# A change to a kernel

A Trainium2 kernel in raw Bass. Each change is traced through the code before it is run; then its result is given, and at the end why.

## The inputs

From the reference program:

~~~python
D_MODEL = 1024
BATCH = 1
SEQ = 512
DEPTH = 2
N_MIXERS = 2
N_HEADS = 16
HEAD_DIM = D_MODEL // N_HEADS
ATTN_WIDTH = N_HEADS * HEAD_DIM
Q_BLOCK = 128
POOL_WINDOWS = (2, 4, 8, 16)
N_POOL_GROUPS = len(POOL_WINDOWS)
POOL_GROUP_DIM = D_MODEL // N_POOL_GROUPS
D_FF = ((8 * D_MODEL // 3 + 255) // 256) * 256
N_ATTN_LAYERS = (DEPTH + 1) // 2
N_POOL_LAYERS = DEPTH // 2
EPS = 1e-6
kernel_name = "stickbreak_pool_interleaved_trunk"
_drawn_inputs = setup_inputs
def setup_inputs(seed: int = 0) -> dict:
    key = jax.random.key(seed)
    ks = jax.random.split(key, 12)
    f32 = jnp.float32
    x = jax.random.normal(ks[0], (BATCH, SEQ, D_MODEL), f32)
    mix_norm = 1.0 + 0.02 * jax.random.normal(ks[1], (DEPTH, D_MODEL), f32)
    ffn_norm = 1.0 + 0.02 * jax.random.normal(ks[2], (DEPTH, D_MODEL), f32)
    attn_w_qkv = jax.random.normal(ks[3], (N_ATTN_LAYERS, D_MODEL, 3 * ATTN_WIDTH), f32) * D_MODEL ** -0.5
    attn_q_norm = 1.0 + 0.02 * jax.random.normal(ks[4], (N_ATTN_LAYERS, HEAD_DIM), f32)
    attn_k_norm = 1.0 + 0.02 * jax.random.normal(ks[5], (N_ATTN_LAYERS, HEAD_DIM), f32)
    attn_w_o = jax.random.normal(ks[6], (N_ATTN_LAYERS, ATTN_WIDTH, D_MODEL), f32) * ATTN_WIDTH ** -0.5
    pool_w = jax.random.normal(ks[7], (N_POOL_LAYERS, N_POOL_GROUPS, POOL_GROUP_DIM, POOL_GROUP_DIM), f32) * POOL_GROUP_DIM ** -0.5
    pool_scale = 1.0 + 0.02 * jax.random.normal(ks[8], (N_POOL_LAYERS, D_MODEL), f32)
    ffn_w_gu = jax.random.normal(ks[9], (DEPTH, D_MODEL, 2 * D_FF), f32) * D_MODEL ** -0.5
    ffn_w_down = jax.random.normal(ks[10], (DEPTH, D_FF, D_MODEL), f32) * D_FF ** -0.5
    return {"x": x, "mix_norm": mix_norm, "ffn_norm": ffn_norm,
            "attn_w_qkv": attn_w_qkv, "attn_q_norm": attn_q_norm, "attn_k_norm": attn_k_norm,
            "attn_w_o": attn_w_o, "pool_w": pool_w, "pool_scale": pool_scale,
            "ffn_w_gu": ffn_w_gu, "ffn_w_down": ffn_w_down}
def setup_inputs(seed=0):
    import zlib
    import numpy as np
    out = dict(_drawn_inputs(seed))
    spreads = {}
    factors = {'mix_norm': 2.856,
     'ffn_norm': 3.239,
     'attn_q_norm': 8.0,
     'attn_k_norm': 8.0,
     'pool_scale': 5.133}
    for name, (base, spread) in spreads.items():
        noise = np.random.default_rng([zlib.crc32(name.encode()), seed]).standard_normal(out[name].shape)
        drawn = base * np.exp(spread * noise) if base else spread * noise
        out[name] = __import__('jax').numpy.asarray(drawn.astype(out[name].dtype))
    for name, factor in factors.items():
        out[name] = (out[name] * factor).astype(out[name].dtype)
    return out
~~~

## The kernel

This version passes the check below. Parts that the changes do not touch are left out, as marked.

~~~python
from contextlib import ExitStack
import numpy as np
import concourse.bass as bass
from concourse import mybir
F32, F32R, BF16, I32 = mybir.dt.float32, mybir.dt.float32r, mybir.dt.bfloat16, mybir.dt.int32
ALU, ACT = mybir.AluOpType, mybir.ActivationFunctionType
P = 128
D, SEQ, HEADS, HD = 1024, 512, 16, 64
DFF = 2816
EPS = 1e-6
KT = D // P
FT = DFF // P
QB = SEQ // P
PAIRS = HEADS // 2
WINDOWS = (2, 4, 8, 16)
PAD = max(WINDOWS)
UK = 8
DOWN_UNITS = ((0, 8), (8, 16), (16, FT))
MASKED = -1e30
ZOFF = (0, 512, 1024, 896)
ZW = tuple(SEQ - P * i for i in range(QB))
ZCOLS = sum(ZW)
USE_WO = PAIRS
USE_GU = (USE_WO + KT // 2, USE_WO + KT // 2 + FT + KT + 1)
USE_DOWN = (USE_GU[0] + FT, USE_GU[1] + FT)
USE_POOL = USE_DOWN[0] + KT
USE_DOWN2 = (PAIRS, PAIRS + KT)
RES_WO, RES_DOWN, RES_POOL = 0, (KT, 3 * KT), 2 * KT
V_MIX, V_FFN, V_SCALE, V_Q, V_K = 0, 2 * KT, 4 * KT, 5 * KT, 5 * KT + 1
def build(nc, x_in, vec_in, inv_in, wqkv, wo, wgu, wdown, wpool, out):
    ctx = ExitStack()
    def sb(name, shape, dt=F32, where=ctx):
        return where.enter_context(nc.sbuf_tensor(name, shape, dt))
    def sem(name):
        return ctx.enter_context(nc.semaphore(name))
    with ctx:
        X = sb("X", [P, KT, SEQ])
        HH = sb("HH", [P, KT, SEQ], F32R)
        HL = sb("HL", [P, KT, SEQ], F32R)
        RAW = [sb(f"RAW{s}", [P, UK * P]) for s in range(3)]
        WH = [sb(f"WH{s}", [P, UK * P], F32R) for s in range(3)]
        WL = [sb(f"WL{s}", [P, UK * P], F32R) for s in range(3)]
        R = sb("R", [P, SEQ])
        SQ = sb("SQ", [P, SEQ])
        SQSUM = sb("SQSUM", [P, SEQ])
        VEC = sb("VEC", [P, 5 * KT + 2])
        INV = sb("INV", [P, len(WINDOWS), 1, PAD])
        EPSC = sb("EPSC", [P, 1])
        ONES = sb("ONES", [P, P])
        PAIRONES = sb("PAIRONES", [P, P])
        IDENT = sb("IDENT", [P, P])
        IDENTB = sb("IDENTB", [P, P], BF16)
        MASKB = sb("MASKB", [P, P], BF16)
        TRIF = sb("TRIF", [P, P])
        NEGTRI = sb("NEGTRI", [P, P], F32R)
        NEGONES = sb("NEGONES", [P, P], F32R)
        with ExitStack() as start:
            XSQ = sb("XSQ", [P, KT, SEQ], where=start)
            HF0 = sb("HF0", [P, KT, SEQ], where=start)
        with ExitStack() as attn:
            OH = sb("OH", [P, PAIRS, SEQ], F32R, attn)
            OL = sb("OL", [P, PAIRS, SEQ], F32R, attn)
            QKF = [sb(f"{n}F", [P, SEQ], where=attn) for n in "QK"]
            QKH = [sb(f"{n}H", [P, SEQ], F32R, attn) for n in "QK"]
            QKL = [sb(f"{n}L", [P, SEQ], F32R, attn) for n in "QK"]
            VT = sb("VT", [P, SEQ], where=attn)
            VH = sb("VH", [P, QB, 4, HD], F32R, attn)
            VL = sb("VL", [P, QB, 4, HD], F32R, attn)
            RS = sb("RS", [P, SEQ], where=attn)
            E = [sb(f"E{h}", [P, ZCOLS], where=attn) for h in range(2)]
            SP = [sb(f"SP{h}", [P, ZCOLS], where=attn) for h in range(2)]
            AH = [sb(f"AH{h}", [P, ZCOLS], F32R, attn) for h in range(2)]
            AL = [sb(f"AL{h}", [P, ZCOLS], F32R, attn) for h in range(2)]
        with ExitStack() as ffn:
            FH = sb("FH", [P, FT, SEQ], F32R, ffn)
            FL = sb("FL", [P, FT, SEQ], F32R, ffn)
            G = sb("G", [P, SEQ], where=ffn)
            S = sb("S", [P, SEQ], where=ffn)
            U = sb("U", [P, SEQ], where=ffn)
            A = sb("A", [P, SEQ], where=ffn)
        Y = [G, S]
        with ExitStack() as pool_mix:
            HP = sb("HP", [P, KT, PAD + SEQ], where=pool_mix)
            WIN = [sb(f"WIN{i}", [P, 2, PAD + SEQ], where=pool_mix) for i in range(2)]
            WINP = [sb(f"WINP{i}", [P, 2, PAD + SEQ], where=pool_mix) for i in range(2)]
            PD = [sb(f"PD{i}", [P, 2, SEQ], where=pool_mix) for i in range(2)]
            W16 = sb("W16", [P, 2, PAD], where=pool_mix)
        PS = ctx.enter_context(nc.psum_tensor("PS", [P, 8 * 512], F32))
        def bank(b, n=1):
            return PS[:, b * 512:(b + n) * 512]
        def ref_order(row):
            return row.rearrange("p (r b) -> p b r", b=QB)
        def by_block(row):
            return row.rearrange("p (b r) -> p b r", b=QB)
        Z = [bank(0, 3)[:, 0:ZCOLS], bank(3, 3)[:, 0:ZCOLS]]
        PROJ, MISC = bank(6), bank(7)
        RES = [bank(6), bank(5)]
        GATE, UP = bank(0), bank(1)
        x_loaded = [sem(f"x_loaded{i}") for i in range(4)]
        vec_loaded, inv_loaded = sem("vec_loaded"), sem("inv_loaded")
# ... lines 101 to 103 left out
        unit_done = [sem(f"unit_done{s}") for s in range(3)]
        stored = [sem(f"stored{i}") for i in range(2)]
        made, const_ready, tri_ready, vzero = sem("made"), sem("const_ready"), sem("tri_ready"), sem("vzero")
        eps_ready, gain_ready, ones_ready = sem("eps_ready"), sem("gain_ready"), sem("ones_ready")
        xsq_done, stats_done, ln_done, r_ready = sem("xsq_done"), sem("stats_done"), sem("ln_done"), sem("r_ready")
        hf_done, hh_done, hl_done = sem("hf_done"), sem("hh_done"), sem("hl_done")
        sq_one, sqsum_done = sem("sq_one"), sem("sqsum_done")
        resid_done = sem("resid_done")
        proj_copied, qksq_done, norm_done = sem("proj_copied"), sem("qksq_done"), sem("norm_done")
        rs_done, qkn_done, qkh_done, qkl_done = sem("rs_done"), sem("qkn_done"), sem("qkh_done"), sem("qkl_done")
        misc_read = sem("misc_read")
        vt_done, vh_done = sem("vt_done"), sem("vh_done")
        z_done, abs_done, exp_done, l_done = sem("z_done"), sem("abs_done"), sem("exp_done"), sem("l_done")
        sp_done, sph_done, spl_done, tail_done = sem("sp_done"), sem("sph_done"), sem("spl_done"), sem("tail_done")
# ... lines 118 to 125 left out
        def _(sp):
            def load(slot, use, src, tiles=UK):
                if not (isinstance(use, int) and use == 0):
                    sp.wait_ge(lo_ready[slot], use)
                sp.dma_start(RAW[slot][:, 0:tiles * P], src).then_inc(raw_full[slot], 16)
            sp.dma_start(VEC[:], vec_in).then_inc(vec_loaded, 16)
            for i in range(4):
                sp.dma_start(X[:, 2 * i:2 * i + 2, :], x_in[:, 2 * i:2 * i + 2, :]).then_inc(x_loaded[i], 16)
            for j in range(3):
                load(j, 0, wqkv[0, j])
            sp.dma_start(INV[:], inv_in).then_inc(inv_loaded, 16)
            with sp.Fori(1, PAIRS) as n:
# ... lines 138 to 154 left out
        def _(pool):
            nc.gpsimd.memset(IDENT[:], 0.0).then_inc(made, 1)
            nc.gpsimd.memset(IDENTB[:], 0.0).then_inc(made, 1)
            nc.gpsimd.memset(MASKB[:], MASKED).then_inc(made, 1)
            nc.gpsimd.memset(TRIF[:], -1.0).then_inc(made, 1)
            nc.gpsimd.memset(PAIRONES[:], 0.0).then_inc(made, 1)
            pool.wait_ge(made, 5)
            for t in (IDENT, IDENTB):
                nc.gpsimd.affine_select(out=t[:], in_=t[:], compare_op=ALU.not_equal, fill=1.0, base=0,
                                        pattern=[[-1, P]], channel_multiplier=1).then_inc(const_ready, 1)
            nc.gpsimd.affine_select(out=MASKB[:], in_=MASKB[:], compare_op=ALU.is_ge, fill=0.0, base=0,
                                    pattern=[[-1, P]], channel_multiplier=1).then_inc(const_ready, 1)
            nc.gpsimd.affine_select(out=TRIF[:], in_=TRIF[:], compare_op=ALU.is_ge, fill=0.0, base=0,
                                    pattern=[[-1, P]], channel_multiplier=1).then_inc(const_ready, 1)
            for h in range(2):
                pool.wait_ge(const_ready, 4 + h)
                nc.gpsimd.memset(PAIRONES[h * HD:(h + 1) * HD, h * HD:(h + 1) * HD], 1.0).then_inc(const_ready, 1)
            pool.wait_ge(hl_done, KT)
            nc.gpsimd.memset(VH[:].bitcast(F32), 0.0).then_inc(vzero, 1)
            nc.gpsimd.memset(VL[:].bitcast(F32), 0.0).then_inc(vzero, 1)
            def qk_square(n, j):
                pool.wait_ge(proj_copied, 3 * n + (j + 1))
                if not (isinstance(n, int) and 2 * n + j == 0):
                    pool.wait_ge(norm_done, 2 * n + j)
                nc.gpsimd.tensor_tensor(SQ[:], QKF[j][:], QKF[j][:], ALU.mult).then_inc(qksq_done, 1)
            def qk_lo(n, j):
                pool.wait_ge(qkh_done, 2 * n + (j + 1))
                nc.gpsimd.tensor_tensor(QKL[j][:], QKF[j][:], QKH[j][:].bitcast(F32), ALU.subtract)\
                    .then_inc(qkl_done, 1)
            def qk_lane(n):
                qk_square(n, 0)
                qk_square(n, 1)
                qk_lo(n, 0)
                qk_lo(n, 1)
            qk_lane(0)
            with pool.Fori(1, PAIRS) as n:
                qk_lane(n)
            def square_sum(round_, first, tiles):
                if round_ == 0:
                    pool.wait_ge(norm_done, 2 * PAIRS)
                else:
                    pool.wait_ge(stats_done, round_ + 1)
                nc.gpsimd.memset(SQSUM[:], 0.0).then_inc(sqsum_done, 1)
                with pool.Fori(0, tiles) as c:
                    pool.wait_ge(sqsum_done, c + ((KT + 1) * round_ + 1))
                    pool.wait_ge(resid_done, c + (first + 1))
                    pool.wait_ge(vec_loaded, 16)
                    nc.gpsimd.tensor_tensor(SQ[:], X[:, c, :], X[:, c, :], ALU.mult).then_inc(sq_one, 1)
                    pool.wait_ge(sq_one, c + (KT * round_ + 1))
                    nc.gpsimd.tensor_tensor(SQSUM[:], SQSUM[:], SQ[:], ALU.add).then_inc(sqsum_done, 1)
            def ffn_mul(layer):
                with pool.Fori(0, FT) as f:
                    pool.wait_ge(s_done, f + (FT * layer + 1))
                    pool.wait_ge(u_done, f + (FT * layer + 1))
                    nc.gpsimd.tensor_tensor(A[:], U[:], S[:], ALU.mult).then_inc(a_done, 1)
# ... lines 210 to 229 left out
        def _(act):
            def hi(slot, use):
                act.wait_ge(raw_full[slot], 16 * use + 16)
                if not (isinstance(use, int) and use == 0):
                    act.wait_ge(unit_done[slot], use)
                nc.scalar.activation(WH[slot][:], RAW[slot][:], ACT.Copy).then_inc(hi_ready[slot], 1)
            def inverse_rms(src, n, round_):
                act.wait_ge(stats_done, round_ + 1)
                nc.scalar.activation(R[:], src, ACT.Ln, bias=EPSC[:], scale=1.0 / n).then_inc(ln_done, 1)
                act.wait_ge(ln_done, round_ + 1)
                nc.scalar.activation(R[:], R[:], ACT.Exp, scale=-0.5).then_inc(r_ready, 1)
            nc.scalar.preload_act_table_set("natural_log_exp_and_others")
            act.wait_ge(eps_ready, 1)
            for k in range(KT):
                act.wait_ge(x_loaded[k // 2], 16)
                nc.scalar.activation(XSQ[:, k, :], X[:, k, :], ACT.Square).then_inc(xsq_done, 1)
            act.wait_ge(const_ready, 6)
            nc.scalar.activation(NEGTRI[:], TRIF[:], ACT.Copy).then_inc(tri_ready, 1)
            hi(0, 0)
            inverse_rms(bank(0), D, 0)
            for k in range(KT):
                act.wait_ge(hf_done, k + 1)
                nc.scalar.activation(HH[:, k, :], HF0[:, k, :], ACT.Copy).then_inc(hh_done, 1)
            hi(1, 0)
            hi(2, 0)
            def copy_qk(n, j):
                act.wait_ge(unit_done[j], n + 1)
                if not isinstance(n, int):
                    act.wait_ge(qkl_done, 2 * n + (j - 1))
                nc.scalar.activation(QKF[j][:], PROJ, ACT.Copy).then_inc(proj_copied, 1)
            def copy_v(n):
                act.wait_ge(unit_done[2], n + 1)
                if isinstance(n, int):
                    act.wait_ge(vzero, 2)
                nc.scalar.activation(VT[:], PROJ, ACT.Copy).then_inc(proj_copied, 1)
            def qk_rms(n, j):
                act.wait_ge(norm_done, 2 * n + (j + 1))
                if not (isinstance(n, int) and 2 * n + j == 0):
                    act.wait_ge(qkn_done, 2 * n + j)
                nc.scalar.activation(RS[:], MISC, ACT.Ln, bias=EPSC[:], scale=1.0 / HD).then_inc(misc_read, 1)
                act.wait_ge(misc_read, j + 1 if isinstance(n, int) else 4 * n + j)
                nc.scalar.activation(RS[:], RS[:], ACT.Exp, scale=-0.5).then_inc(rs_done, 1)
            def qk_hi(n, j):
                act.wait_ge(qkn_done, 2 * n + (j + 1))
                nc.scalar.activation(QKH[j][:], QKF[j][:], ACT.Copy).then_inc(qkh_done, 1)
            copy_qk(0, 0)
            hi(0, 1)
            copy_qk(0, 1)
            qk_rms(0, 0)
            qk_hi(0, 0)
            copy_v(0)
            qk_rms(0, 1)
            qk_hi(0, 1)
            def softplus_parts(a, h):
                act.wait_ge(abs_done, 2 * a + (h + 1))
                nc.scalar.activation(E[h][:], E[h][:], ACT.Exp, scale=-1.0).then_inc(exp_done, 1)
                act.wait_ge(exp_done, 2 * a + (h + 1))
                nc.scalar.activation(E[h][:], E[h][:], ACT.Ln, bias=1.0).then_inc(l_done, 1)
            def v_hi(a):
                act.wait_ge(vt_done, a + 1)
                nc.scalar.activation(VH[:, :, 0:4:3, :], MISC.rearrange("p (b h d) -> p b h d", b=QB, h=2),
                                     ACT.Copy).then_inc(vh_done, 1)
            def probs(a, h):
                act.wait_ge(tail_done, 2 * a + (h + 1))
                nc.scalar.activation(E[h][:], Z[h], ACT.Exp).then_inc(prob_done, 1)
            def o_hi(a):
                act.wait_ge(o_done, a + 1)
                act.wait_ge(vec_loaded, 16)
                nc.scalar.activation(ref_order(OH[:, a, :]), by_block(MISC), ACT.Copy).then_inc(oh_done, 1)
            with act.Fori(0, PAIRS - 1) as a:
                n = a + 1
                hi(1, n)
                softplus_parts(a, 0)
                softplus_parts(a, 1)
                hi(2, n)
                copy_qk(n, 0)
                v_hi(a)
                hi(0, n + 1)
                copy_qk(n, 1)
                qk_rms(n, 0)
                probs(a, 0)
                qk_hi(n, 0)
                probs(a, 1)
                qk_rms(n, 1)
                qk_hi(n, 1)
                copy_v(n)
                o_hi(a)
            a = PAIRS - 1
            hi(1, USE_WO)
            softplus_parts(a, 0)
            softplus_parts(a, 1)
            v_hi(a)
            probs(a, 0)
            probs(a, 1)
            o_hi(a)
            def next_hi(c, first, gains):
                act.wait_ge(resid_done, c + (first + 1))
                act.wait_ge(vec_loaded, 16)
                nc.scalar.activation(HH[:, c, :], X[:, c, :], ACT.Copy, scale=VEC[:, bass.ds(gains + c, 1)])\
                    .then_inc(hh_done, 1)
            def wo_pair(i, prepared=False):
                if not prepared:
                    hi(1, i + USE_WO)
                hi(0, i + (USE_WO + 1))
                next_hi(2 * i, RES_WO, V_FFN)
                next_hi(2 * i + 1, RES_WO, V_FFN)
# ... lines 336 to 338 left out
            def f_hi(layer, f):
                act.wait_ge(a_done, f + (FT * layer + 1))
                act.wait_ge(vec_loaded, 16)
                nc.scalar.activation(FH[:, f, :], A[:], ACT.Copy).then_inc(fh_done, 1)
            def gate_up(layer, f):
                hi(1, f + USE_GU[layer])
                if not (isinstance(f, int) and f == 0):
                    f_hi(layer, f - 1)
                if isinstance(f, int):
                    inverse_rms(MISC, D, layer * 2 + 1)
                act.wait_ge(g_done, f + (FT * layer + 1))
                nc.scalar.activation(S[:], G[:], ACT.Silu).then_inc(s_done, 1)
                hi(0, f + (USE_GU[layer] + 1))
# ... lines 352 to 356 left out
                def down(c, last=False):
                    hi(1, c + USE_DOWN[layer])
                    hi(2, c + USE_DOWN2[layer])
                    if not last:
                        hi(0, c + (USE_DOWN[layer] + 1))
                def store(c, j):
                    act.wait_ge(resid_done, c + (RES_DOWN[1] + 1))
                    act.dma_start(out[:, c, :], Y[j][:]).then_inc(stored[j], 16)
# ... lines 365 to 393 left out
        def _(dve):
            def lo(slot, use):
                dve.wait_ge(hi_ready[slot], use + 1)
                nc.vector.tensor_tensor(WL[slot][:], RAW[slot][:], WH[slot][:].bitcast(F32), ALU.subtract)\
                    .then_inc(lo_ready[slot], 1)
            nc.vector.memset(EPSC[:], EPS).then_inc(eps_ready, 1)
            nc.vector.memset(ONES[:], 1.0).then_inc(ones_ready, 1)
            nc.vector.memset(NEGONES[:].bitcast(F32), -1.0).then_inc(tri_ready, 1)
            dve.wait_ge(vec_loaded, 16)
            nc.vector.tensor_scalar(VEC[:, V_Q:V_Q + 1], VEC[:, V_Q:V_Q + 1], HD ** -0.5, None, ALU.mult)\
                .then_inc(gain_ready, 1)
            lo(0, 0)
            dve.wait_ge(r_ready, 1)
            def start_hi(k):
                nc.vector.scalar_tensor_tensor(HF0[:, k, :], X[:, k, :], VEC[:, V_MIX + k:V_MIX + k + 1], R[:],
                                               ALU.mult, ALU.mult).then_inc(hf_done, 1)
            def start_lo(k):
                dve.wait_ge(hh_done, k + 1)
                nc.vector.tensor_tensor(HL[:, k, :], HF0[:, k, :], HH[:, k, :].bitcast(F32), ALU.subtract)\
                    .then_inc(hl_done, 1)
            start_hi(0)
            for k in range(1, KT):
                start_hi(k)
                start_lo(k - 1)
            start_lo(KT - 1)
            lo(1, 0)
            lo(2, 0)
            lo(0, 1)
            def qk_norm(n, j):
                dve.wait_ge(rs_done, 2 * n + (j + 1))
                dve.wait_ge(gain_ready, 1)
                nc.vector.scalar_tensor_tensor(QKF[j][:], QKF[j][:], VEC[:, V_Q + j:V_Q + j + 1], RS[:],
                                               ALU.mult, ALU.mult).then_inc(qkn_done, 1)
            qk_norm(0, 0)
            qk_norm(0, 1)
            def score_abs(a, h):
                dve.wait_ge(z_done, 2 * a + (h + 1))
                nc.vector.tensor_scalar(E[h][:].bitcast(I32), Z[h].bitcast(I32), 0x7FFFFFFF, None, ALU.bitwise_and)\
                    .then_inc(abs_done, 1)
            def softplus(a, h):
                dve.wait_ge(l_done, 2 * a + (h + 1))
                nc.vector.scalar_tensor_tensor(SP[h][:], Z[h], 0.0, E[h][:], ALU.max, ALU.add).then_inc(sp_done, 1)
                dve.wait_ge(sp_done, 2 * a + (h + 1))
                nc.vector.tensor_copy(AH[h][:], SP[h][:]).then_inc(sph_done, 1)
                dve.wait_ge(sph_done, 2 * a + (h + 1))
                nc.vector.tensor_tensor(AL[h][:], SP[h][:], AH[h][:].bitcast(F32), ALU.subtract).then_inc(spl_done, 1)
            def v_lo(a):
                dve.wait_ge(vh_done, a + 1)
                nc.vector.tensor_tensor(VL[:, :, 0:4:3, :], MISC.rearrange("p (b h d) -> p b h d", b=QB, h=2),
                                        VH[:, :, 0:4:3, :].bitcast(F32), ALU.subtract).then_inc(misc_read, 1)
            def probs_split(a, h):
                dve.wait_ge(prob_done, 2 * a + (h + 1))
                nc.vector.tensor_copy(AH[h][:], E[h][:]).then_inc(ph_done, 1)
                dve.wait_ge(ph_done, 2 * a + (h + 1))
                nc.vector.tensor_tensor(AL[h][:], E[h][:], AH[h][:].bitcast(F32), ALU.subtract).then_inc(pl_done, 1)
            def o_lo(a):
                dve.wait_ge(oh_done, a + 1)
                nc.vector.tensor_tensor(ref_order(OL[:, a, :]), by_block(MISC), ref_order(OH[:, a, :].bitcast(F32)),
                                        ALU.subtract)\
                    .then_inc(misc_read, 1)
            with dve.Fori(0, PAIRS - 1) as a:
                n = a + 1
                lo(1, n)
                score_abs(a, 0)
                score_abs(a, 1)
                softplus(a, 0)
                softplus(a, 1)
                lo(2, n)
                v_lo(a)
                lo(0, n + 1)
                qk_norm(n, 0)
                probs_split(a, 0)
                probs_split(a, 1)
                qk_norm(n, 1)
                o_lo(a)
            a = PAIRS - 1
            lo(1, USE_WO)
            score_abs(a, 0)
            score_abs(a, 1)
            softplus(a, 0)
            softplus(a, 1)
            v_lo(a)
            probs_split(a, 0)
            probs_split(a, 1)
            o_lo(a)
            def residual(c, first, done_sem, done, bank_):
                dve.wait_ge(done_sem, done)
                nc.vector.tensor_tensor(X[:, c, :], RES[bank_], X[:, c, :], ALU.add).then_inc(resid_done, 1)
            def next_lo(c, before, gains):
                dve.wait_ge(hh_done, c + (before + 1))
                nc.vector.scalar_tensor_tensor(HL[:, c, :], X[:, c, :], VEC[:, bass.ds(gains + c, 1)],
                                               HH[:, c, :].bitcast(F32), ALU.mult, ALU.subtract).then_inc(hl_done, 1)
            def wo_pair(i, prepared=False):
                if not prepared:
                    lo(1, i + USE_WO)
                residual(2 * i, RES_WO, unit_done[0], i + (USE_WO + 1), 0)
                lo(0, i + (USE_WO + 1))
                next_lo(2 * i, KT, V_FFN)
                residual(2 * i + 1, RES_WO, unit_done[1], i + (USE_WO + 1), 1)
                next_lo(2 * i + 1, KT, V_FFN)
# ... lines 494 to 496 left out
            def f_lo(layer, f):
                dve.wait_ge(fh_done, f + (FT * layer + 1))
                nc.vector.tensor_tensor(FL[:, f, :], A[:], FH[:, f, :].bitcast(F32), ALU.subtract).then_inc(fl_done, 1)
            def gate_up(layer, f):
                lo(1, f + USE_GU[layer])
                if not (isinstance(f, int) and f == 0):
                    f_lo(layer, f - 1)
                if isinstance(f, int):
                    dve.wait_ge(r_ready, layer * 2 + 2)
                dve.wait_ge(unit_done[0], f + (USE_GU[layer] + 1))
                nc.vector.tensor_tensor(G[:], GATE, R[:], ALU.mult).then_inc(g_done, 1)
                lo(0, f + (USE_GU[layer] + 1))
                dve.wait_ge(unit_done[1], f + (USE_GU[layer] + 1))
                nc.vector.tensor_tensor(U[:], UP, R[:], ALU.mult).then_inc(u_done, 1)
# ... lines 511 to 550 left out
            def pool_residual(g):
                for c in (2 * g, 2 * g + 1):
                    j = c % 2
                    if g < len(WINDOWS) - 1:
                        dve.wait_ge(pool_done, c + 1)
                    else:
                        dve.wait_ge(unit_done[j], USE_POOL + 1)
                    nc.vector.scalar_tensor_tensor(X[:, c, :], RES[j], VEC[:, V_SCALE + c:V_SCALE + c + 1], X[:, c, :],
                                                   ALU.mult, ALU.add).then_inc(resid_done, 1)
# ... lines 560 to 597 left out
        def _(pe):
            def passes(out_, wh, wl, xh, xl, start, stop=False, check=False):
                nc.tensor.matmul(out_, wh, xh, start=start, stop=False, skip_group_check=check)
                nc.tensor.matmul(out_, wh, xl, start=False, stop=False, skip_group_check=check)
                return nc.tensor.matmul(out_, wl, xh, start=False, stop=stop, skip_group_check=check)
            def unit(slot, use, out_, xh, xl, x0=0, tiles=UK, first=True, last=True, step=None, w0=0):
                pe.wait_ge(lo_ready[slot], use + 1)
                for k in range(tiles):
                    if step is not None:
                        pe.wait_ge(hl_done, step + k + 1)
                    w = slice((w0 + k) * P, (w0 + k + 1) * P)
                    mm = passes(out_, WH[slot][:, w], WL[slot][:, w], xh[:, x0 + k, :], xl[:, x0 + k, :],
                                first and k == 0, last and k == tiles - 1)
                return mm
            pe.wait_ge(ones_ready, 1)
            pe.wait_ge(const_ready, 6)
            for k in range(KT):
                pe.wait_ge(xsq_done, k + 1)
                mm = nc.tensor.matmul(bank(0), ONES[:], XSQ[:, k, :], start=k == 0, stop=k == KT - 1)
            mm.then_inc(stats_done, 1)
            def project(n, j, step=None):
                if not (isinstance(n, int) and 3 * n + j == 0):
                    pe.wait_ge(proj_copied, 3 * n + j)
                unit(j, n, PROJ, HH, HL, step=step).then_inc(unit_done[j], 1)
            def qk_sums(n, j):
                pe.wait_ge(qksq_done, 2 * n + (j + 1))
                if not isinstance(n, int):
                    pe.wait_ge(misc_read, 4 * n + (j - 1))
                elif j:
                    pe.wait_ge(misc_read, 1)
                nc.tensor.matmul(MISC, PAIRONES[:], SQ[:], start=True, stop=True).then_inc(norm_done, 1)
            project(0, 0, step=0)
            project(0, 1)
            qk_sums(0, 0)
            project(0, 2)
            qk_sums(0, 1)
            pe.wait_ge(tri_ready, 2)
            pe.wait_ge(vzero, 2)
            def scores(a):
                pe.wait_ge(qkl_done, 2 * a + 2)
                for h in range(2):
                    hp = slice(h * HD, (h + 1) * HD)
                    for i in range(QB):
                        passes(Z[h][:, ZOFF[i]:ZOFF[i] + ZW[i]], QKH[1][hp, i * P:(i + 1) * P],
                               QKL[1][hp, i * P:(i + 1) * P], QKH[0][hp, i * P:], QKL[0][hp, i * P:],
                               start=i < 3, check=True)
                for h in range(2):
                    for i in range(QB):
                        mm = nc.tensor.matmul(Z[h][:, ZOFF[i]:ZOFF[i] + P], IDENTB[:], MASKB[:], start=False,
                                              stop=True, skip_group_check=True)
                    mm.then_inc(z_done, 1)
            def turn_v(a):
                pe.wait_ge(proj_copied, 3 * a + 3)
                pe.wait_ge(misc_read, 4 * a + 2)
                for b in range(QB):
                    mm = nc.tensor.transpose(MISC[:, b * P:(b + 1) * P], VT[:, b * P:(b + 1) * P], IDENT[:])
                mm.then_inc(vt_done, 1)
            def tails(a, h):
                pe.wait_ge(spl_done, 2 * a + (h + 1))
                for part in (AH[h], AL[h]):
                    for i in range(QB):
                        for j in range(i, QB):
                            mm = nc.tensor.matmul(Z[h][:, ZOFF[i] + (j - i) * P:ZOFF[i] + ZW[i]],
                                                  NEGTRI[:] if i == j else NEGONES[:],
                                                  part[:, ZOFF[j]:ZOFF[j] + ZW[j]],
                                                  start=False, stop=True, skip_group_check=True)
                mm.then_inc(tail_done, 1)
            def mix_values(a, read):
                pe.wait_ge(misc_read, read)
                for h in range(2):
                    pe.wait_ge(pl_done, 2 * a + (h + 1))
                    vh = VH[:, :, 2 * h:2 * h + 2, :].rearrange("p b h d -> p b (h d)")
                    vl = VL[:, :, 2 * h:2 * h + 2, :].rearrange("p b h d -> p b (h d)")
                    for i in range(QB):
                        z = slice(ZOFF[i], ZOFF[i] + ZW[i])
                        mm = passes(MISC[:, i * P:], vh[:, i, :], vl[:, i, :], AH[h][:, z], AL[h][:, z],
                                    start=h == 0 and i == 0, stop=h == 1 and i == QB - 1)
                mm.then_inc(o_done, 1)
            with pe.Fori(0, PAIRS - 1) as a:
                n = a + 1
                scores(a)
                project(n, 0)
                turn_v(a)
                project(n, 1)
                qk_sums(n, 0)
                tails(a, 0)
# ... lines 684 to 687 left out
            a = PAIRS - 1
            scores(a)
            turn_v(a)
            pe.wait_ge(proj_copied, 3 * PAIRS)
            unit(0, USE_WO, RES[0], OH, OL, tiles=KT - 1, last=False)
            tails(a, 0)
            tails(a, 1)
            mix_values(a, 4 * a + 3)
            pe.wait_ge(misc_read, 4 * PAIRS)
            unit(0, USE_WO, RES[0], OH, OL, x0=KT - 1, tiles=1, first=False, w0=KT - 1).then_inc(unit_done[0], 1)
            unit(1, USE_WO, RES[1], OH, OL).then_inc(unit_done[1], 1)
            with pe.Fori(1, KT // 2) as i:
                for j in range(2):
                    pe.wait_ge(resid_done, 2 * i + (j - 1))
                    unit(j, i + USE_WO, RES[j], OH, OL).then_inc(unit_done[j], 1)
            def sum_squares():
                nc.tensor.matmul(MISC, ONES[:], SQSUM[:], start=True, stop=True).then_inc(stats_done, 1)
            def gate_up(layer, f):
                first = isinstance(f, int)
                if not (first and layer == 0):
                    pe.wait_ge(g_done, f + FT * layer)
                unit(0, f + USE_GU[layer], GATE, HH, HL, step=KT * (layer + 1) if first else None)\
                    .then_inc(unit_done[0], 1)
                if first:
                    pe.wait_ge(sqsum_done, (KT + 1) * (2 * layer + 1))
                    sum_squares()
                if not (first and layer == 0):
                    pe.wait_ge(u_done, f + FT * layer)
                unit(1, f + USE_GU[layer], UP, HH, HL).then_inc(unit_done[1], 1)
# ... lines 717 to 739 left out
def kernel(x, mix_norm, ffn_norm, attn_w_qkv, attn_q_norm, attn_k_norm, attn_w_o,
# ... lines 741 to 743 left out
    def tiles(v):
        return np.asarray(v).reshape(-1, P).T
# ... lines 746 to 763 left out
    for name, a in arrays.items():
        ins[f"in_{name}"] = np.ascontiguousarray(a)
        args.append(nc.dram_tensor(f"in_{name}", ins[f"in_{name}"].shape, F32, kind="ExternalInput").ap())
    out = nc.dram_tensor("out_y", (P, KT, SEQ), F32, kind="ExternalOutput").ap()
# ... lines 768 to 772 left out
~~~

## The check

Each version is built for the chip and then run in the instruction-level simulator with its race detector on. The run must end, and the outputs must be finite and agree with the reference within bounds. A version can fail by a data race, a semaphore race, a deadlock, NaN or inf, wrong values, a read of memory that it has not written, or a refusal by the build. The simulator fills memory that was never written with NaN and refuses most reads of bytes that still belong to an earlier tile.

## Change 1, to the kernel above

~~~diff
--- before.py
+++ after.py
@@ -47,7 +47,8 @@
         INV = sb("INV", [P, len(WINDOWS), 1, PAD])
         EPSC = sb("EPSC", [P, 1])
         ONES = sb("ONES", [P, P])
-        PAIRONES = sb("PAIRONES", [P, P])
+        PAIRONESF = sb("PAIRONESF", [P, P])
+        PAIRONES = sb("PAIRONES", [P, P], F32R)
         IDENT = sb("IDENT", [P, P])
         IDENTB = sb("IDENTB", [P, P], BF16)
         MASKB = sb("MASKB", [P, P], BF16)
@@ -56,7 +57,6 @@
         NEGONES = sb("NEGONES", [P, P], F32R)
         with ExitStack() as start:
             XSQ = sb("XSQ", [P, KT, SEQ], where=start)
-            HF0 = sb("HF0", [P, KT, SEQ], where=start)
         with ExitStack() as attn:
             OH = sb("OH", [P, PAIRS, SEQ], F32R, attn)
             OL = sb("OL", [P, PAIRS, SEQ], F32R, attn)
@@ -67,6 +67,8 @@
             VH = sb("VH", [P, QB, 4, HD], F32R, attn)
             VL = sb("VL", [P, QB, 4, HD], F32R, attn)
             RS = sb("RS", [P, SEQ], where=attn)
+            SQH = sb("SQH", [P, SEQ], F32R, attn)
+            SQL = sb("SQL", [P, SEQ], F32R, attn)
             E = [sb(f"E{h}", [P, ZCOLS], where=attn) for h in range(2)]
             SP = [sb(f"SP{h}", [P, ZCOLS], where=attn) for h in range(2)]
             AH = [sb(f"AH{h}", [P, ZCOLS], F32R, attn) for h in range(2)]
@@ -106,12 +108,12 @@
         made, const_ready, tri_ready, vzero = sem("made"), sem("const_ready"), sem("tri_ready"), sem("vzero")
         eps_ready, gain_ready, ones_ready = sem("eps_ready"), sem("gain_ready"), sem("ones_ready")
         xsq_done, stats_done, ln_done, r_ready = sem("xsq_done"), sem("stats_done"), sem("ln_done"), sem("r_ready")
-        hf_done, hh_done, hl_done = sem("hf_done"), sem("hh_done"), sem("hl_done")
+        hh_done, hl_done, xsum_done = sem("hh_done"), sem("hl_done"), sem("xsum_done")
         sq_one, sqsum_done = sem("sq_one"), sem("sqsum_done")
         resid_done = sem("resid_done")
-        proj_copied, qksq_done, norm_done = sem("proj_copied"), sem("qksq_done"), sem("norm_done")
+        qksq_done, qksh_done, qksl_done, norm_done = sem("qksq_done"), sem("qksh_done"), sem("qksl_done"), sem("norm_done")
         rs_done, qkn_done, qkh_done, qkl_done = sem("rs_done"), sem("qkn_done"), sem("qkh_done"), sem("qkl_done")
-        misc_read = sem("misc_read")
+        proj_read, misc_read = sem("proj_read"), sem("misc_read")
         vt_done, vh_done = sem("vt_done"), sem("vh_done")
         z_done, abs_done, exp_done, l_done = sem("z_done"), sem("abs_done"), sem("exp_done"), sem("l_done")
         sp_done, sph_done, spl_done, tail_done = sem("sp_done"), sem("sph_done"), sem("spl_done"), sem("tail_done")
@@ -131,7 +133,9 @@
             sp.dma_start(VEC[:], vec_in).then_inc(vec_loaded, 16)
             for i in range(4):
                 sp.dma_start(X[:, 2 * i:2 * i + 2, :], x_in[:, 2 * i:2 * i + 2, :]).then_inc(x_loaded[i], 16)
-            for j in range(3):
+                if i == 0:
+                    load(0, 0, wqkv[0, 0])
+            for j in range(1, 3):
                 load(j, 0, wqkv[0, j])
             sp.dma_start(INV[:], inv_in).then_inc(inv_loaded, 16)
             with sp.Fori(1, PAIRS) as n:
@@ -157,7 +161,7 @@
             nc.gpsimd.memset(IDENTB[:], 0.0).then_inc(made, 1)
             nc.gpsimd.memset(MASKB[:], MASKED).then_inc(made, 1)
             nc.gpsimd.memset(TRIF[:], -1.0).then_inc(made, 1)
-            nc.gpsimd.memset(PAIRONES[:], 0.0).then_inc(made, 1)
+            nc.gpsimd.memset(PAIRONESF[:], 0.0).then_inc(made, 1)
             pool.wait_ge(made, 5)
             for t in (IDENT, IDENTB):
                 nc.gpsimd.affine_select(out=t[:], in_=t[:], compare_op=ALU.not_equal, fill=1.0, base=0,
@@ -168,15 +172,24 @@
                                     pattern=[[-1, P]], channel_multiplier=1).then_inc(const_ready, 1)
             for h in range(2):
                 pool.wait_ge(const_ready, 4 + h)
-                nc.gpsimd.memset(PAIRONES[h * HD:(h + 1) * HD, h * HD:(h + 1) * HD], 1.0).then_inc(const_ready, 1)
-            pool.wait_ge(hl_done, KT)
+                nc.gpsimd.memset(PAIRONESF[h * HD:(h + 1) * HD, h * HD:(h + 1) * HD], 1.0).then_inc(const_ready, 1)
+            pool.wait_ge(xsum_done, KT - 1)
             nc.gpsimd.memset(VH[:].bitcast(F32), 0.0).then_inc(vzero, 1)
             nc.gpsimd.memset(VL[:].bitcast(F32), 0.0).then_inc(vzero, 1)
             def qk_square(n, j):
-                pool.wait_ge(proj_copied, 3 * n + (j + 1))
+                if j == 0:
+                    pool.wait_ge(proj_read, 3 * n + 1)
+                elif isinstance(n, int):
+                    pool.wait_ge(misc_read, 1)
+                else:
+                    pool.wait_ge(misc_read, 4 * n)
+                nc.gpsimd.tensor_tensor(SQ[:], QKF[j][:], QKF[j][:], ALU.mult).then_inc(qksq_done, 1)
                 if not (isinstance(n, int) and 2 * n + j == 0):
                     pool.wait_ge(norm_done, 2 * n + j)
-                nc.gpsimd.tensor_tensor(SQ[:], QKF[j][:], QKF[j][:], ALU.mult).then_inc(qksq_done, 1)
+                pool.wait_ge(qksq_done, 2 * n + (j + 1))
+                nc.gpsimd.tensor_copy(SQH[:], SQ[:]).then_inc(qksh_done, 1)
+                pool.wait_ge(qksh_done, 2 * n + (j + 1))
+                nc.gpsimd.tensor_tensor(SQL[:], SQ[:], SQH[:].bitcast(F32), ALU.subtract).then_inc(qksl_done, 1)
             def qk_lo(n, j):
                 pool.wait_ge(qkh_done, 2 * n + (j + 1))
                 nc.gpsimd.tensor_tensor(QKL[j][:], QKF[j][:], QKH[j][:].bitcast(F32), ALU.subtract)\
@@ -191,7 +204,8 @@
                 qk_lane(n)
             def square_sum(round_, first, tiles):
                 if round_ == 0:
-                    pool.wait_ge(norm_done, 2 * PAIRS)
+                    pool.wait_ge(stats_done, 1)
+                    pool.wait_ge(qksl_done, 2 * PAIRS)
                 else:
                     pool.wait_ge(stats_done, round_ + 1)
                 nc.gpsimd.memset(SQSUM[:], 0.0).then_inc(sqsum_done, 1)
@@ -240,49 +254,49 @@
                 nc.scalar.activation(R[:], R[:], ACT.Exp, scale=-0.5).then_inc(r_ready, 1)
             nc.scalar.preload_act_table_set("natural_log_exp_and_others")
             act.wait_ge(eps_ready, 1)
-            for k in range(KT):
-                act.wait_ge(x_loaded[k // 2], 16)
-                nc.scalar.activation(XSQ[:, k, :], X[:, k, :], ACT.Square).then_inc(xsq_done, 1)
+            def start_square(i):
+                for k in (2 * i, 2 * i + 1):
+                    nc.scalar.activation(XSQ[:, k, :], X[:, k, :], ACT.Square).then_inc(xsq_done, 1)
+            act.wait_ge(vec_loaded, 16)
+            for i in range(KT // 2):
+                act.wait_ge(x_loaded[i], 16)
+                for k in (2 * i, 2 * i + 1):
+                    nc.scalar.activation(HH[:, k, :], X[:, k, :], ACT.Copy, scale=VEC[:, V_MIX + k:V_MIX + k + 1])\
+                        .then_inc(hh_done, 1)
+                if i == 0:
+                    hi(0, 0)
+                else:
+                    start_square(i - 1)
+            start_square(KT // 2 - 1)
             act.wait_ge(const_ready, 6)
             nc.scalar.activation(NEGTRI[:], TRIF[:], ACT.Copy).then_inc(tri_ready, 1)
-            hi(0, 0)
+            nc.scalar.activation(PAIRONES[:], PAIRONESF[:], ACT.Copy).then_inc(tri_ready, 1)
+            hi(1, 0)
             inverse_rms(bank(0), D, 0)
-            for k in range(KT):
-                act.wait_ge(hf_done, k + 1)
-                nc.scalar.activation(HH[:, k, :], HF0[:, k, :], ACT.Copy).then_inc(hh_done, 1)
-            hi(1, 0)
             hi(2, 0)
-            def copy_qk(n, j):
-                act.wait_ge(unit_done[j], n + 1)
-                if not isinstance(n, int):
-                    act.wait_ge(qkl_done, 2 * n + (j - 1))
-                nc.scalar.activation(QKF[j][:], PROJ, ACT.Copy).then_inc(proj_copied, 1)
-            def copy_v(n):
-                act.wait_ge(unit_done[2], n + 1)
-                if isinstance(n, int):
-                    act.wait_ge(vzero, 2)
-                nc.scalar.activation(VT[:], PROJ, ACT.Copy).then_inc(proj_copied, 1)
             def qk_rms(n, j):
                 act.wait_ge(norm_done, 2 * n + (j + 1))
                 if not (isinstance(n, int) and 2 * n + j == 0):
                     act.wait_ge(qkn_done, 2 * n + j)
-                nc.scalar.activation(RS[:], MISC, ACT.Ln, bias=EPSC[:], scale=1.0 / HD).then_inc(misc_read, 1)
-                act.wait_ge(misc_read, j + 1 if isinstance(n, int) else 4 * n + j)
+                if j == 0:
+                    nc.scalar.activation(RS[:], PROJ, ACT.Ln, bias=EPSC[:], scale=1.0 / HD).then_inc(proj_read, 1)
+                    act.wait_ge(proj_read, 3 * n + 2)
+                else:
+                    nc.scalar.activation(RS[:], MISC, ACT.Ln, bias=EPSC[:], scale=1.0 / HD).then_inc(misc_read, 1)
+                    act.wait_ge(misc_read, 2 if isinstance(n, int) else 4 * n + 1)
                 nc.scalar.activation(RS[:], RS[:], ACT.Exp, scale=-0.5).then_inc(rs_done, 1)
             def qk_hi(n, j):
                 act.wait_ge(qkn_done, 2 * n + (j + 1))
                 nc.scalar.activation(QKH[j][:], QKF[j][:], ACT.Copy).then_inc(qkh_done, 1)
-            copy_qk(0, 0)
             hi(0, 1)
-            copy_qk(0, 1)
             qk_rms(0, 0)
             qk_hi(0, 0)
-            copy_v(0)
             qk_rms(0, 1)
             qk_hi(0, 1)
-            def softplus_parts(a, h):
+            def score_exp(a, h):
                 act.wait_ge(abs_done, 2 * a + (h + 1))
                 nc.scalar.activation(E[h][:], E[h][:], ACT.Exp, scale=-1.0).then_inc(exp_done, 1)
+            def score_ln(a, h):
                 act.wait_ge(exp_done, 2 * a + (h + 1))
                 nc.scalar.activation(E[h][:], E[h][:], ACT.Ln, bias=1.0).then_inc(l_done, 1)
             def v_hi(a):
@@ -299,26 +313,27 @@
             with act.Fori(0, PAIRS - 1) as a:
                 n = a + 1
                 hi(1, n)
-                softplus_parts(a, 0)
-                softplus_parts(a, 1)
+                score_exp(a, 0)
+                v_hi(a)
+                score_ln(a, 0)
+                score_exp(a, 1)
+                score_ln(a, 1)
                 hi(2, n)
-                copy_qk(n, 0)
-                v_hi(a)
                 hi(0, n + 1)
-                copy_qk(n, 1)
                 qk_rms(n, 0)
                 probs(a, 0)
                 qk_hi(n, 0)
                 probs(a, 1)
                 qk_rms(n, 1)
                 qk_hi(n, 1)
-                copy_v(n)
                 o_hi(a)
             a = PAIRS - 1
             hi(1, USE_WO)
-            softplus_parts(a, 0)
-            softplus_parts(a, 1)
+            score_exp(a, 0)
             v_hi(a)
+            score_ln(a, 0)
+            score_exp(a, 1)
+            score_ln(a, 1)
             probs(a, 0)
             probs(a, 1)
             o_hi(a)
@@ -400,31 +415,48 @@
             nc.vector.memset(ONES[:], 1.0).then_inc(ones_ready, 1)
             nc.vector.memset(NEGONES[:].bitcast(F32), -1.0).then_inc(tri_ready, 1)
             dve.wait_ge(vec_loaded, 16)
+            def add_square(k):
+                dve.wait_ge(xsq_done, k + 1)
+                if k > 1:
+                    dve.wait_ge(xsum_done, k - 1)
+                nc.vector.tensor_tensor(SQSUM[:], XSQ[:, 0, :] if k == 1 else SQSUM[:], XSQ[:, k, :], ALU.add)\
+                    .then_inc(xsum_done, 1)
             nc.vector.tensor_scalar(VEC[:, V_Q:V_Q + 1], VEC[:, V_Q:V_Q + 1], HD ** -0.5, None, ALU.mult)\
                 .then_inc(gain_ready, 1)
-            lo(0, 0)
-            dve.wait_ge(r_ready, 1)
-            def start_hi(k):
-                nc.vector.scalar_tensor_tensor(HF0[:, k, :], X[:, k, :], VEC[:, V_MIX + k:V_MIX + k + 1], R[:],
-                                               ALU.mult, ALU.mult).then_inc(hf_done, 1)
-            def start_lo(k):
+            for k in range(KT):
                 dve.wait_ge(hh_done, k + 1)
-                nc.vector.tensor_tensor(HL[:, k, :], HF0[:, k, :], HH[:, k, :].bitcast(F32), ALU.subtract)\
-                    .then_inc(hl_done, 1)
-            start_hi(0)
-            for k in range(1, KT):
-                start_hi(k)
-                start_lo(k - 1)
-            start_lo(KT - 1)
+                nc.vector.scalar_tensor_tensor(HL[:, k, :], X[:, k, :], VEC[:, V_MIX + k:V_MIX + k + 1],
+                                               HH[:, k, :].bitcast(F32), ALU.mult, ALU.subtract).then_inc(hl_done, 1)
+                if k == 1:
+                    lo(0, 0)
+                if k >= 3:
+                    add_square(k - 2)
+            for k in (KT - 2, KT - 1):
+                add_square(k)
             lo(1, 0)
             lo(2, 0)
-            lo(0, 1)
+            def scale_qk(n, j):
+                dve.wait_ge(unit_done[j], n + 1)
+                if isinstance(n, int):
+                    dve.wait_ge(r_ready, 1)
+                    dve.wait_ge(vzero, 2)
+                else:
+                    dve.wait_ge(qkl_done, 2 * n + (j - 1))
+                nc.vector.tensor_tensor(QKF[j][:], (PROJ, MISC)[j], R[:], ALU.mult)\
+                    .then_inc((proj_read, misc_read)[j], 1)
+            def scale_v(n):
+                dve.wait_ge(unit_done[2], n + 1)
+                nc.vector.tensor_tensor(VT[:], PROJ, R[:], ALU.mult).then_inc(proj_read, 1)
             def qk_norm(n, j):
                 dve.wait_ge(rs_done, 2 * n + (j + 1))
                 dve.wait_ge(gain_ready, 1)
                 nc.vector.scalar_tensor_tensor(QKF[j][:], QKF[j][:], VEC[:, V_Q + j:V_Q + j + 1], RS[:],
                                                ALU.mult, ALU.mult).then_inc(qkn_done, 1)
+            scale_qk(0, 0)
+            lo(0, 1)
+            scale_qk(0, 1)
             qk_norm(0, 0)
+            scale_v(0)
             qk_norm(0, 1)
             def score_abs(a, h):
                 dve.wait_ge(z_done, 2 * a + (h + 1))
@@ -456,23 +488,26 @@
                 lo(1, n)
                 score_abs(a, 0)
                 score_abs(a, 1)
+                v_lo(a)
                 softplus(a, 0)
+                scale_qk(n, 0)
                 softplus(a, 1)
                 lo(2, n)
-                v_lo(a)
+                scale_qk(n, 1)
                 lo(0, n + 1)
                 qk_norm(n, 0)
                 probs_split(a, 0)
                 probs_split(a, 1)
                 qk_norm(n, 1)
+                scale_v(n)
                 o_lo(a)
             a = PAIRS - 1
             lo(1, USE_WO)
             score_abs(a, 0)
             score_abs(a, 1)
+            v_lo(a)
             softplus(a, 0)
             softplus(a, 1)
-            v_lo(a)
             probs_split(a, 0)
             probs_split(a, 1)
             o_lo(a)
@@ -609,29 +644,28 @@
                     mm = passes(out_, WH[slot][:, w], WL[slot][:, w], xh[:, x0 + k, :], xl[:, x0 + k, :],
                                 first and k == 0, last and k == tiles - 1)
                 return mm
+            def project(n, j, step=None):
+                if j == 1:
+                    if not isinstance(n, int):
+                        pe.wait_ge(misc_read, 4 * n - 1)
+                elif not (isinstance(n, int) and j == 0):
+                    pe.wait_ge(proj_read, 3 * n + j)
+                unit(j, n, MISC if j == 1 else PROJ, HH, HL, step=step).then_inc(unit_done[j], 1)
+            def qk_sums(n, j):
+                pe.wait_ge(qksl_done, 2 * n + (j + 1))
+                out_ = (PROJ, MISC)[j]
+                nc.tensor.matmul(out_, PAIRONES[:], SQH[:], start=True, stop=False)
+                nc.tensor.matmul(out_, PAIRONES[:], SQL[:], start=False, stop=True).then_inc(norm_done, 1)
+            project(0, 0, step=0)
             pe.wait_ge(ones_ready, 1)
-            pe.wait_ge(const_ready, 6)
-            for k in range(KT):
-                pe.wait_ge(xsq_done, k + 1)
-                mm = nc.tensor.matmul(bank(0), ONES[:], XSQ[:, k, :], start=k == 0, stop=k == KT - 1)
-            mm.then_inc(stats_done, 1)
-            def project(n, j, step=None):
-                if not (isinstance(n, int) and 3 * n + j == 0):
-                    pe.wait_ge(proj_copied, 3 * n + j)
-                unit(j, n, PROJ, HH, HL, step=step).then_inc(unit_done[j], 1)
-            def qk_sums(n, j):
-                pe.wait_ge(qksq_done, 2 * n + (j + 1))
-                if not isinstance(n, int):
-                    pe.wait_ge(misc_read, 4 * n + (j - 1))
-                elif j:
-                    pe.wait_ge(misc_read, 1)
-                nc.tensor.matmul(MISC, PAIRONES[:], SQ[:], start=True, stop=True).then_inc(norm_done, 1)
-            project(0, 0, step=0)
+            pe.wait_ge(xsum_done, KT - 1)
+            nc.tensor.matmul(bank(0), ONES[:], SQSUM[:], start=True, stop=True).then_inc(stats_done, 1)
             project(0, 1)
+            pe.wait_ge(tri_ready, 3)
             qk_sums(0, 0)
             project(0, 2)
             qk_sums(0, 1)
-            pe.wait_ge(tri_ready, 2)
+            pe.wait_ge(const_ready, 6)
             pe.wait_ge(vzero, 2)
             def scores(a):
                 pe.wait_ge(qkl_done, 2 * a + 2)
@@ -641,13 +675,12 @@
                         passes(Z[h][:, ZOFF[i]:ZOFF[i] + ZW[i]], QKH[1][hp, i * P:(i + 1) * P],
                                QKL[1][hp, i * P:(i + 1) * P], QKH[0][hp, i * P:], QKL[0][hp, i * P:],
                                start=i < 3, check=True)
-                for h in range(2):
                     for i in range(QB):
                         mm = nc.tensor.matmul(Z[h][:, ZOFF[i]:ZOFF[i] + P], IDENTB[:], MASKB[:], start=False,
                                               stop=True, skip_group_check=True)
                     mm.then_inc(z_done, 1)
             def turn_v(a):
-                pe.wait_ge(proj_copied, 3 * a + 3)
+                pe.wait_ge(proj_read, 3 * a + 3)
                 pe.wait_ge(misc_read, 4 * a + 2)
                 for b in range(QB):
                     mm = nc.tensor.transpose(MISC[:, b * P:(b + 1) * P], VT[:, b * P:(b + 1) * P], IDENT[:])
@@ -676,8 +709,8 @@
             with pe.Fori(0, PAIRS - 1) as a:
                 n = a + 1
                 scores(a)
+                turn_v(a)
                 project(n, 0)
-                turn_v(a)
                 project(n, 1)
                 qk_sums(n, 0)
                 tails(a, 0)
@@ -688,7 +721,6 @@
             a = PAIRS - 1
             scores(a)
             turn_v(a)
-            pe.wait_ge(proj_copied, 3 * PAIRS)
             unit(0, USE_WO, RES[0], OH, OL, tiles=KT - 1, last=False)
             tails(a, 0)
             tails(a, 1)
~~~

### Trace

1. Hunks in order.
- `PAIRONESF` (F32) added, `PAIRONES` becomes F32R; `HF0` removed; `SQH`, `SQL` added to the `attn` scope.
- Semaphores: `hf_done`, `proj_copied` go; `xsum_done`, `qksh_done`, `qksl_done`, `proj_read` come.
- SP: slot 0's first load moves behind the first X load.
- Pool: builds `PAIRONESF`; VH/VL memsets follow `xsum_done`; `qk_square` gets new waits and splits SQ; `square_sum` round 0 gets new waits.
- ACT: HH = X·gain; squares; PAIRONES copy; `copy_qk`, `copy_v` removed; `qk_rms` reads PROJ or MISC; loop reordered.
- DVE: `add_square` into SQSUM; HL; `scale_qk`, `scale_v`; loop reordered.
- PE: K goes to MISC (bank 7); `qk_sums` takes two matmuls; one stats matmul; masks per head; `turn_v` earlier; the last `proj_copied` wait is dropped.

2. Counts. `proj_read` per pair n: `scale_qk(n,0)` gives 3n+1, the Ln of `qk_rms(n,0)` 3n+2, `scale_v(n)` 3n+3. `misc_read`: pair 0 gives 1 (`scale_qk(0,1)`) and 2 (Ln). Trip a, n=a+1: `v_lo` 4a+3 = 4n−1, `scale_qk(n,1)` 4n, Ln 4n+1, `o_lo` 4n+2. For n=1 that is 3, 4, 5, 6; for n=7, 27 to 30; the tail adds 31 and 32, matching `4 * a + 3` and `4 * PAIRS`.

3. Can two engines' increments swap? `scale_qk(n,0)` needs `unit_done[0]`, after `proj_read >= 3n`. The Ln needs `norm_done`, behind `qksl_done`, behind `proj_read >= 3n+1`. `scale_v` needs `unit_done[2]`, after `3 * n + j` = 3n+2. For MISC: `turn_v(a)` waits 4a+2, `project(n,1)` waits 4n−1, `qk_square(n,1)` waits 4n, and `o_lo` follows `mix_values`. The in-loop `mix_values` call lies in lines 684 to 687, which are left out. The MISC Ln is still increment 4n+1 = 4a+5, as in the passing order (v_lo, Ln, Ln, o_lo), so the unchanged argument still fits. `tri_ready` now has three increments and one wait, at 3. Every value has one producer.

4. PSUM banks. `qk_sums(n,0)` overwrites PROJ after `qksl_done >= 2n+1`, so after DVE read it. `qk_sums(n,1)` overwrites MISC after `misc_read >= 4n`, through Pool. The dropped `proj_copied` wait guarded RES[0] = bank 6; `turn_v(7)` just before waits `proj_read >= 24`, which is `scale_v(7)`. `scores(0)` overwrites bank 0 after `qkl_done >= 2`, downstream of `r_ready`. Per-head masks: `score_abs(a,0)` reads banks 0 to 2 while PE writes banks 3 to 5. No conflict on printed lines.

5. SQ, SQH, SQL. SQ is rewritten before the `norm_done` wait; its readers are now Pool's own copy and subtract, earlier in program order, each core on its own partitions in FIFO order. SQH/SQL are overwritten after `norm_done >= 2n+j`. The final SQ reader is covered by `qksl_done >= 16`; SQSUM's memset follows `stats_done >= 1`.

6. XSQ overlay, in bytes per partition. `start` closes before `attn` opens, so both begin at one base. XSQ is 8×512×4 = 16384 B, which is OH exactly; OL, QKF and the rest lie above it. `o_hi(0)` writes OH long after `xsum_done >= 7`. The memsets' new wait is therefore more than VH needs. `add_square` runs k=1..5 in the loop, then 6, 7: seven increments, and `xsum_done >= k-1` covers the SQSUM read.

7. Start-up progress. ACT: HH0, HH1, `hi(0,0)`, HH2, HH3, squares 0, 1, and so on, waiting only on DMAs. DVE `add_square(1)` at k=3 needs `xsq_done >= 2`, delivered after HH3. PE `project(0,0)` waits `lo_ready[0]`, `hl_done`; the stats matmul follows; ACT `hi(1,0)`, `inverse_rms`, `hi(2,0)`, then `hi(0,1)` needing `unit_done[0] >= 1`. `qk_square(0,1)` needs `scale_qk(0,1)`, then `norm_done >= 1`; PE reaches `qk_sums(0,0)` without K's square. `project(0,2)` needs ACT's Ln, which needs only `norm_done >= 1`. No cycle.

8. Loop progress, trip a=0 (n=1). PE: `scores(0)`, `turn_v(0)` (`proj_read` 3, `misc_read` 2), `project(1,0)` (`lo(0,1)` done in the prologue). DVE `v_lo(0)` needs `v_hi(0)`, reached after `score_exp(0,0)`. `scale_qk(1,0)` needs `unit_done[0] >= 2`, `qkl_done >= 1`. `project(1,1)` needs `v_lo` and `lo(1,1)`. `scale_qk(1,1)` needs `unit_done[1] >= 2`, `qkl_done >= 2`. `qk_sums(1,0)` needs Pool, which needs `proj_read >= 4`. `lo(0,2)` needs `hi(0,2)`, behind `hi(2,1)`. `qk_norm(1,1)` needs `qk_sums(1,1)`, issued after the tails and not behind `scale_v`. Trips 3 and 6 shift every count by the same stride and close alike.

9. VT. `scale_v(n)` overwrites it after `unit_done[2] >= n+1`; matmuls complete in program order, so `turn_v(a)`'s transposes are finished. R is next overwritten after `stats_done >= 2`, behind all attention work on PE.

10. VH against PE readers. `v_hi(a)` waits `vt_done >= a+1`, posted after `mix_values(a-1)` in PE order. The removed `copy_v` carried `vzero >= 2` on ACT; PE waits `vzero` before `scores(0)`, so `vt_done` carries it.

11. E and AH. `score_abs(a,h)` overwrites E after `z_done`, posted after `mix_values(a-1)`, which waits for `pl_done` from `probs_split(a-1,h)`. `softplus(a,0)` overwrites AH[0] after `l_done`, behind `z_done`, posted after `mix_values(a-1)`. Closed by matmul order.

12. Operands. `scale_qk` has one PSUM input and R in SBUF, as the PSUM page of the Trainium skill requires. Pool touches SBUF only. `tensor_copy(SQH, SQ)` on Pool writes F32R; Pool's `qk_lo` writes F32R by `tensor_tensor`, and on a Pool copy to F32R the Trainium skill does not say. The matmul `PAIRONES` × `SQH` pairs F32R with F32R; PAIRONES is written by ACT after `const_ready >= 6` and read after `tri_ready >= 3`.

13. Space. Persistent: X, HH, HL 49152; nine weight buffers 36864; R, SQ, SQSUM 6144; VEC 168, INV 256, EPSC 4; six F32-size squares plus PAIRONESF 3584, two bf16 512: 96684. `attn`: 32768 + 12288 + 2048 + 8192 + 2048 + 4096 new + 8×5120 = 102400. `ffn`: 2×45056 + 8192 = 98304. Peak 199084 B against about 212992 B usable: it fits. Recount of squares: ONES, PAIRONESF, PAIRONES, IDENT, TRIF, NEGTRI, NEGONES are seven, 3584 B, as used.

14. Values. R is per token, along the free axis, replicated over partitions by ONES, so (W·(x·g))·R equals W·(x·g·R). HH + HL restores x·g whatever rounding HH takes; SQH + SQL restores SQ likewise.

15. Weighing. No printed line gives a certain fault. The riskiest accesses are Pool's rewrite of SQ, ordered after its last reader, the subtract, only by Pool's own program order when j=1 (the `misc_read` wait comes from DVE), and `qk_sums(n,1)` overwriting MISC, closed by `pe.wait_ge(qksl_done, 2 * n + (j + 1))` behind `misc_read >= 4n`. A race report on the former, or a build refusal of the Pool F32R copy, remains possible but is not established. The version is expected to pass.

Verdict before the run: it passes the check (chance of passing: 66 in 100).

### Result

The version failed with a data race.

~~~text
RaceCondition: Serialization hazard (Pool instruction with Q7 core 0 writing SBUF partitions 64-79 then Pool instruction with Q7 core 4 writing SBUF partitions 64-79): the earlier instruction is Pool instruction #16 and engine Pool is only synchronized with Pool instructions through #15 when the current instruction issues; two Q7 cores both reading, or both writing, the same 16 SBUF partitions at the same time can corrupt data and hang the Pool engine (seen on trn2 hardware). Make the Pool engine wait for the earlier instruction's completion before it issues the current one.
Earlier instruction:
I-234 :  PL Memset wait:S[const_ready]>=5 out=[dt.float32@PAIRONESF_set+8256:[[128, 64], [1, 64]]] mode=Const constant=1065353216  update:S[const_ready]++1
Current instruction:
I-236 :  PL Memset wait:S[xsum_done]>=7 out=[dt.float32@VH_set:[[1024, 128], [1, 1024]]] mode=Const constant=0  update:S[vzero]++1
~~~

## Trying a fix

The message names two Pool memsets. The earlier, #16, is the `h = 1` write of `PAIRONESF`, itself issued after `const_ready >= 5`. Its operand starts at partition 64, so core 0 writes 64-79. The current one zeroes `VH` from partition 0, so core 4 writes 64-79. Pool had waited only for instructions through #15. The old `pool.wait_ge(hl_done, KT)` followed ACT's `const_ready >= 6`, through R, HF0 and HH, and so covered that memset. Its replacement `pool.wait_ge(xsum_done, KT - 1)` sets the fault off: DVE's sums need squares of X, which ACT issues before its `const_ready` wait. A repair can make Pool wait for the sixth `const_ready` increment before the `VH` memset. A wait there keeps the early start-up; later printed Pool compute starts at partition 0.

~~~diff
--- before.py
+++ after.py
@@ -174,4 +174,5 @@
                 pool.wait_ge(const_ready, 4 + h)
                 nc.gpsimd.memset(PAIRONESF[h * HD:(h + 1) * HD, h * HD:(h + 1) * HD], 1.0).then_inc(const_ready, 1)
+            pool.wait_ge(const_ready, 6)
             pool.wait_ge(xsum_done, KT - 1)
             nc.gpsimd.memset(VH[:].bitcast(F32), 0.0).then_inc(vzero, 1)
~~~

Four `affine_select` and two `PAIRONESF` increments make exactly 6, all from Pool and all issued before the new wait, so it cannot deadlock and covers #16. `VL` follows `VH` with the same core mapping. No space or count changes. The remaining risk is a fault hidden behind this one: Pool's `SQ` rewrite at `j = 1` rests on per-core order after its own subtract, and the `mix_values` call in the loop is left out. Neither looks like a fault. Chance of passing: 85 in 100.

The patched version failed with a data race.

~~~text
RaceCondition: Single-core race (core 0)
WRITE(SQ) without proper synchronization with prior op READ(SQ) which is Pool instruction #21, but this WRITE is only synchronized with Pool instructions through #20.
Prior Instruction I-244 :  PL TensorTensor wait:S[qksh_done]>=1 out=[dt.float32r@SQL_set:[[512, 128], [1, 512]]] in=[dt.float32@SQ_set:[[512, 128], [1, 512]], dt.float32@SQH_set:[[512, 128], [1, 512]]] op=AluOpType.subtract  update:S[qksl_done]++1
Current Instruction I-246 :  PL TensorTensor wait:S[misc_read]>=1 out=[dt.float32@SQ_set:[[512, 128], [1, 512]]] in=[dt.float32@KF_set:[[512, 128], [1, 512]], dt.float32@KF_set:[[512, 128], [1, 512]]] op=AluOpType.mult  update:S[qksq_done]++1
~~~

### A second try, on top of the first

The first fault is gone; that cause held. A second one, which it hid, now shows: the first forecast took it for safe, as step 5 of the trace did. I-244 subtracts `SQH` from `SQ` for Q and is Pool #21. I-246 writes `SQ` from `KF` after only `misc_read >= 1`, given by DVE's `scale_qk(0, 1)`, which waits for K's projection and not that subtract. Pool is synchronized through #20, the copy. The change moved the product ahead of `norm_done` and made Pool its reader. For `j == 1` the repair must wait for Q's subtract, `qksl_done >= 2 * n + 1`. For `j == 0`, `scale_qk(n, 0)` already waits `qkl_done >= 2 * n - 1`, after both earlier subtracts; `square_sum` waits for all 16.

~~~diff
--- before.py
+++ after.py
@@ -185,4 +185,6 @@
                 else:
                     pool.wait_ge(misc_read, 4 * n)
+                if j == 1:
+                    pool.wait_ge(qksl_done, 2 * n + 1)
                 nc.gpsimd.tensor_tensor(SQ[:], QKF[j][:], QKF[j][:], ALU.mult).then_inc(qksq_done, 1)
                 if not (isinstance(n, int) and 2 * n + j == 0):
~~~

Pair n's Q subtract is increment 2n+1 of `qksl_done`: #1 for pair 0, #15 for pair 7. It is issued earlier on Pool, so the wait closes the overwrite without a cycle, and K's square still precedes the `norm_done` wait. No space or increment changes. Other printed rewrites by the same engine (`SQH`, `RS`, `QKF`, `E`, `AH`) pass through another engine's semaphore or a wait on the engine's own. Left-out lines, such as the in-loop `mix_values` count, remain the risk. Chance of passing: 86 in 100.

The patched version passed the check.

The check reported no further fault behind this one. The patched version was not run on a chip. The patch cures what the second run reported: the `SQ` overwrite at `j == 1` now waits for the subtract to complete. It gives up starting K's square while Q's subtract is unfinished; the square stays ahead of the `norm_done` wait. "Neither looks like a fault" in the first forecast was false for `SQ`.

## Why change 1 failed

Two Q7 cores must not both read, or both write, the same 16 partitions at once, whichever tensors they touch. The message gives this rule, with "seen on trn2 hardware". The Trainium skill's "GPSIMD Engine Reference" agrees that consecutive Pool instructions are no barrier between cores: each core starts the next one when it has finished its own share.

The second rule is the race detector's: it reports a Pool overwrite unless a wait or an explicit drain shows the earlier Pool read complete. Here the subtract and the product both start at partition 0 and cover the same 128 partitions, so each core rewrites only what it has itself read. The runs do not show that a chip would go wrong at `SQ`; there the wait may serve the check alone.

The trace in hindsight. Step 6 went wrong: "The memsets' new wait is therefore more than VH needs." It treated the memsets' wait as an overlay guard and never listed what `hl_done >= KT` carried. Step 7's "waiting only on DMAs" (it omits `eps_ready`) nearly shows the loss. No step looked at the Pool neighbour before the `VH` memset, the only Pool instruction printed that starts at partition 64.

Step 5 closed the rewrite of `SQ` on Pool's program order, each core on its own partitions; the second run shows that the check does not accept that order. Step 15 named this rewrite among the riskiest accesses and the missing semaphore with it, yet held that "No printed line gives a certain fault", although both faults lie on printed lines.

The F32R `tensor_copy` of step 12 was built without refusal and stays in the patched version. The counts of steps 2 and 13 recount correctly. Step 3's "Every value has one producer" does not hold for `tri_ready`, to which DVE and ACT both add with no order between them. The printed wait, at 3, counts all three increments, so nothing failed there.

To carry over. When a change swaps the semaphore that a Pool instruction waits on, follow the old and the new count back through the other engines and list which earlier Pool completions each implied. Check above all a preceding Pool instruction that starts at another partition. When a change moves a buffer's reader onto the engine that rewrites it, look for a semaphore that orders the rewrite after the read; program order did not satisfy the check here.
